# A change to a kernel

A Trainium2 kernel in raw Bass. Each change is traced through the code before it is run; then its result is given, and at the end why.

## The inputs

From the reference program:

~~~python
D_MODEL = 1024
BATCH = 1
SEQ = 256
DEPTH = 2
N_MEM = 256
XA_HEADS = 4
XA_HD = D_MODEL // XA_HEADS
W_A = D_MODEL
H_A = 8
HD_A = W_A // H_A
CONV_A = 4
C_RG = 8.0
W_B = D_MODEL // 2
POOL_WINDOWS = (2, 4, 8, 16)
G_B = len(POOL_WINDOWS)
HD_B = W_B // G_B
IN_AB = 2 * W_A + W_B
OUT_AB = W_A + W_B
CONV_C = 31
D_FF = 3 * D_MODEL
CONV_F = 3
EPS = 1e-6
N_EVEN = (DEPTH + 1) // 2
N_ODD = DEPTH // 2
DEPTH_2 = 1
HEAD_DIM = 64
BLOCK = 128
DIL_PATTERNS = ((128, 1), (512, 4), (2048, 16))
N_DIL_GROUPS = 3
DIL_HEADS_PER_GROUP = 8
DIL_HEADS = N_DIL_GROUPS * DIL_HEADS_PER_GROUP
DIL_WIDTH = DIL_HEADS * HEAD_DIM
DIL_MERGED = DIL_HEADS_PER_GROUP * HEAD_DIM
SWA_WINDOW = 128
SWA_Q_HEADS = 16
SWA_KV_HEADS = 2
SWA_Q_WIDTH = SWA_Q_HEADS * HEAD_DIM
SWA_KV_WIDTH = SWA_KV_HEADS * HEAD_DIM
IN_WIDTHS = (DIL_WIDTH, DIL_WIDTH, DIL_WIDTH, SWA_Q_WIDTH, SWA_KV_WIDTH, SWA_KV_WIDTH, D_MODEL, D_MODEL)
IN_WIDTH = sum(IN_WIDTHS)
MOE_GROUPS = 4
EXPERTS_PER_GROUP = 8
def setup_inputs(seed=0):
    out = dict(first_inputs(seed))
    for name, value in second_inputs(seed + 1).items():
        if name != "x":
            out[name + "_2"] = value
    return out
def setup_inputs(seed=0):
    import zlib
    import numpy as np
    out = dict(_drawn_inputs(seed))
    spreads = {}
    factors = {'a_gate_x_b': 8.0,
     'a_gate_a_b': 8.0,
     'c_norm': 8.501,
     'c_b_pw1': 14.597,
     'c_ln_b': 7.907,
     'c_b_pw2': 2.7,
     'xa_norm': 8.0,
     'xa_mem_norm': 6.512,
     'f_dw_b': 8.106,
     'b_group_2': 8.0,
     'b_router_2': 2.939,
     'c_dw_b': 8.0,
     'c_ln_g': 3.129}
    for name, (base, spread) in spreads.items():
        noise = np.random.default_rng([zlib.crc32(name.encode()), seed]).standard_normal(out[name].shape)
        drawn = base * np.exp(spread * noise) if base else spread * noise
        out[name] = __import__('jax').numpy.asarray(drawn.astype(out[name].dtype))
    for name, factor in factors.items():
        out[name] = (out[name] * factor).astype(out[name].dtype)
    return out
~~~

## The kernel

This version passes the check below. Parts that the changes do not touch are left out, as marked.

~~~python
from contextlib import ExitStack, contextmanager
import numpy as np
import concourse.bass as bass
from concourse import mybir
F32 = mybir.dt.float32
F32R = mybir.dt.float32r
ACT = mybir.ActivationFunctionType
ALU = mybir.AluOpType
AX = mybir.AxisListType
P = 128
T = 256
TT = T // P
D = 1024
KC = D // P
# ... lines 15 to 35 left out
AHEAD = 3
# ... lines 37 to 40 left out
PHASES = [("abin", 20), ("gk", 12), ("v0", 8), ("about", 12), ("q0", 8), ("wo0", 8),
          ("f0", 3 * FJ), ("pw1", 16), ("k1", 8), ("cw", CW), ("v1", 8), ("pw2", 8), ("q1", 8), ("wo1", 8),
          ("f1", 3 * FJ), ("win", 62), ("brd", 4), ("brs", 8), ("wout", 8), ("moe", EXPERT * NE)]
S0, _n = {}, 0
for _name, _k in PHASES:
    S0[_name] = _n
    _n += _k
NSLAB = _n
COLS = [("ab_norm", 8), ("a_conv_w", 8 * CONV_A), ("a_conv_b", 8), ("a_gate_x_b", 8), ("a_gate_a_b", 8),
# ... lines 50 to 53 left out
        ("final_norm", 8), ("g_mix", 8), ("g_ffn", 8), ("g_final", 8), ("sinks", 16), ("r_bias", 36)]
C0, _n = {}, 0
for _name, _k in COLS:
    C0[_name] = _n
    _n += _k
NCOL = _n
# ... lines 60 to 67 left out
def x_count(order, l, kind=None, h=0, qt=0):
    total = sum(X_PARTS[k] for k, _ in order)
    at = order.index((kind, h)) if kind else 0
    return total * l + sum(X_PARTS[k] for k, _ in order[:at]) + qt + 1
def x_bank(kind, h):
    order = [(k, n) for k, n in X_PE if k != "score"]
    return sum(X_PARTS[k] for k, _ in order[:order.index((kind, h))])
HEADS2 = [("d", i) for i in range(4)] + [("s", i) for i in range(8)]
NH = len(HEADS2)
def groups(m):
    return 3 if m < 4 else 1
def heads_of(m):
    kind, i = HEADS2[m]
    return (2 * i, 2 * i + 1) if kind == "d" else (i, i + 8)
def before(m):
# ... lines 83 to 90 stand in the diff
_uses("q0", "v" * 8)
_uses("x0", "".join("aa" if k == "turn" else "v" for k, _ in X_PE if k != "score"))
_uses("f0", "vv" * FJ)
_uses("pw1", "v" * 16)
_uses("k1", "v" * 8)
_uses("v1", "v" * 4)
_uses("q1", "v" * 8)
_uses("x1", "".join("aa" if k == "turn" else "v" for k, _ in X_PE if k != "score"))
# ... lines 99 to 110 left out
ACCS = {n: i for i, n in enumerate(["about", "wo0", "f0", "pw2", "wo1", "f1", "brd", "brs", "wout", "moe"])}
KB = 1024
MAP = [("raw", 48), ("wh", 16), ("wl", 16), ("x", 8), ("ah", 8), ("al", 8), ("mh", 8), ("ml", 8),
       ("yh", 12), ("yl", 12), ("arena", 46), ("konst", 6.5), ("cols", 3.25), ("tmp", 7), ("memr", 1)]
# ... lines 115 to 118 left out
def glu_slab(base, J, kind, j):
    if kind == "d":
        return base + (6 + 3 * j if j <= J - 3 else 3 * J - (J - j))
    g = 2 * j if j < 2 else 4 + 3 * (j - 2)
    return base + g + (kind == "u")
# ... lines 124 to 154 left out
class At:
    def __init__(self, base, step=0, i=None):
        self.base, self.step, self.i = base, step, i
    def __add__(self, k):
        return At(self.base + k, self.step, self.i)
    def of(self, f):
        a = f(self.base)
        if self.i is None:
            return a
        return self.i * (f(self.base + self.step) - a) + a
class Program:
    def __init__(self, eng, chain):
        self.eng, self.chain, self.count, self.last, self.before = eng, chain, {}, None, []
    def done(self, ins, sem=None):
        sem = self.chain if sem is None else sem
        if self.last is not None:
            self.before = self.before[-1:] + [(self.last, self.count[self.last.name])]
        ins.then_inc(sem, 1)
        base, k = self.count.get(sem.name, (None, 0))
        self.count[sem.name] = (base, k + 1)
        self.last = sem
    def fence(self, back=0):
        if self.last is not None:
            sem, (base, k) = self.before[-back] if back else (self.last, self.count[self.last.name])
            self.eng.wait_ge(sem, k if base is None else base + k)
    @contextmanager
    def loop(self, trips, raised, last):
        self.fence()
        before = {s.name: self.count.get(s.name, (None, 0))[1] for s in raised}
        with self.eng.Fori(0, trips) as i:
            for s, k in raised.items():
                self.count[s.name] = (i * k + before[s.name], 0)
# ... lines 187 to 193 left out
def program(nc, stream, experts, cols_in, konst_in, masks_in, x_in, mem_in, router_in, out):
    ctx = ExitStack()
    with ctx:
# ... lines 197 to 200 left out
        def S(name):
            if name not in sems:
                sems[name] = ctx.enter_context(nc.semaphore(name))
            return sems[name]
# ... lines 205 to 213 left out
        yh = sb("yh", "yh", 0, [P, 12, T], F32R)
# ... lines 215 to 217 left out
        cols = sb("cols", "cols", 0, [P, NCOL])
        ident = sb("ident", "konst", 0, [P, P])
        inv = sb("inv_count", "konst", 0.5, [P, 4, T])
        masks = sb("masks", "konst", 0.5, [P, 4, 3 * P])
# ... lines 222 to 231 left out
        shifted0 = sb("shifted0", "yh", 0, [P, EARLY_C, TURNS, T + CONV_C - TURNS + 1])
# ... lines 233 to 242 left out
        sc = sb("sc", "raw", 24, [P, 2, 2, 3, 3 * P])
# ... lines 244 to 262 left out
        ring_y = sb("ring_y", "yh", 0, [P, 6, SLAB])
# ... lines 264 to 287 left out
        rstd_b = sb("rstd_b", "tmp", 5.5, [P, T])
        sm = sb("small", "tmp", 6.5, [P, 128])
        ms, rcol, mhalf = sm[:, 0:2], sm[:, 2:4], sm[:, 4:6]
        ms_first, ms_final, r_final = sm[:, 80:82], sm[:, 82:84], sm[:, 84:86]
        both_gains = sm[:, 88:96]
        gain_squares = sb("gain_squares", "arena", 8, [P, KC, 32])
# ... lines 294 to 300 stand in the diff
        acc = [ctx.enter_context(nc.psum_tensor(f"acc{n}", [P, 512], F32)) for n in range(4)]
        def acc_of(n):
            return acc[n // 2][:, (n % 2) * T:(n % 2) * T + T]
        def wout_of(n):
            return pw[n // 2][:, (n % 2) * T:(n % 2) * T + T]
        def col(name, n=0, step=0, i=None):
            if i is None:
                return cols[:, C0[name] + n:C0[name] + n + 1]
            return cols[:, bass.ds(i * step + (C0[name] + n), 1)]
# ... lines 310 to 344 left out
        def wait_acc(eng, phase, n):
            n |= 1
            if n < KC - 1:
                eng.wait_ge(acc_full, (KC - 1) * ACCS[phase] + n + 1)
            else:
                wait_slab(eng, At(S0[phase] + dict(PHASES)[phase] - 1))
        def wait_new_x(eng, phase, c):
            eng.wait_ge(acc_out, KC * ACCS[phase] + c + 1)
# ... lines 353 to 369 left out
            period(15, None)
        def per_trip(p, i):
            return At(p, 4 if i is not None else 0, i)
        def score_bank(m, g, e):
            if m > 4:
                return pw[e]
# ... lines 376 to 381 stand in the diff
            return slice(0, P) if qt == 0 else slice(P, 3 * P)
        def sink_pair(tile, m):
            return tile.rearrange("p (e h) -> p h e", e=2)[:, m - 4, :]
        def glu_steps(J):
            trips = (J - 6) // 4
            return trips, 4 + 4 * trips
        @block.sync
        def _(sp):
            def load(s, d=None):
# ... lines 391 to 397 left out
                if b == SHORT1 + HALF:
                    sp.wait_ge(S("attn2_hi"), NH)
                src = stream[d.base] if d.i is None else \
# ... lines 401 to 442 left out
            def load_experts(m, d):
# ... lines 444 to 446 left out
                elif n == 0:
                    sp.wait_ge(S("attn2_hi"), NH)
                elif n == RAW - idle:
                    sp.wait_ge(S("mixed_lo"), KC)
                elif RAW - idle + 4 <= n < RAW + 4:
                    for slot in (n - (RAW - idle) - 4, n - (RAW - idle) - 3):
                        wait_split(sp, At(max(s for s in range(S0["moe"]) if slot_of(s) == slot)))
                elif n == RAW + 4:
                    wait_slab(sp, At(S0["moe"] - 1))
                elif n == RING - 2:
                    sp.wait_ge(S("h_turned"), 4)
                src = experts[d.base] if d.i is None else \
# ... lines 459 to 484 left out
        def _(act):
            A = Program(act, S("scalar_chain"))
            def split(s):
                if s.base >= S0["moe"] or unsplit(s.base):
                    return
                wait_raw(act, s)
                if S0["v1"] <= s.base < S0["v1"] + SPLIT:
                    wait_slab(act, s + -(SPLIT + CW))
                elif S0["q0"] <= s.base < S0["q0"] + SPLIT:
                    wait_slab(act, s + -(SPLIT + 12))
                elif s.base >= S0["gk"] + SPLIT:
                    wait_slab(act, s + -SPLIT)
                A.done(act.activation(wh[:, s.base % SPLIT, :], raw[:, slot_of(s.base), :], ACT.Copy), w_hi)
# ... lines 498 to 505 left out
            act.dma_start(cols[:], cols_in).then_inc(S("cols_in"), 16)
            act.dma_start(ident[:], konst_in[:, 0:P]).then_inc(S("const_in"), 16)
# ... lines 508 to 575 left out
            act.dma_start(masks[:], masks_in).then_inc(S("masks_in"), 16)
            def row_splits(phase):
                for n in range(dict(PHASES)[phase]):
                    split(At(S0[phase] + n + AHEAD))
            def x_exp(l, h):
                for qt in range(TT):
                    r = 2 * h + qt
                    act.wait_ge(S("cross_max"), 2 * XH * l + r + 1)
                    A.done(act.activation(prob[:, h % 2, qt, :], acc[1 + r % 3][:, 0:T], ACT.Exp,
                                          bias=nmax[:, qt:qt + 1], accum_out=den[:, qt:qt + 1]), S("cross_scalar"))
# ... lines 586 to 614 left out
            def glu(name, J):
                base = S0[name]
                def step(j, i=None):
                    def slab(kind):
                        return At(glu_slab(base, J, kind, j), 12 if i is not None else 0, i)
                    jj = At(j, 4 if i is not None else 0, i)
# ... lines 621 to 627 left out
                    if 2 <= j < J - 1:
                        split(At(slab("u").base + 1 + AHEAD, 12 if i is not None else 0, i))
                    act.wait_ge(S("ffn_hidden"), (jj + 1).of(lambda n: n + ffn0(name)))
                    A.done(act.activation(yh[:, j % 4, :], hid[:, j % 2, :], ACT.Copy), S("ffn_hid_hi"))
# ... lines 632 to 649 left out
            row_splits("wo0")
# ... lines 651 to 653 left out
            def glu_tanh(c):
                wait_emptied(act, USE0["pw1"] + 2 * c + 1)
                tb = t[2 * (c % 2) + 1][:]
                A.done(act.activation(tb, tb, ACT.Tanh, bias=hbc[:, c:c + 1], scale=0.5), S("glu_tanh"))
# ... lines 658 to 663 left out
            for c in range(KC):
                wait_slab(act, At(S0["cw"] + c))
                A.done(act.activation(cv[:, c, :], conv_acc(c)[:, 0:T], ACT.Identity, bias=col("c_dw_b", c)),
# ... lines 667 to 673 left out
            for c in range(KC):
                act.wait_ge(S("ln_scaled"), c + 1)
                A.done(act.activation(cv[:, c, :], cv[:, c, :], ACT.Silu, bias=col("c_ln_b", c),
                                      scale=col("c_ln_g", c)))
                A.fence()
                A.done(act.activation(yh[:, c, :], cv[:, c, :], ACT.Copy), S("ln_hi"))
                if c % 2 == 1:
                    split(At(S0["v1"] + 7 + c // 2))
            row_splits("pw2")
            squares(x, lambda c: wait_new_x(act, "pw2", c), "xa_norm1")
            cross(1)
            row_splits("wo1")
# ... lines 686 to 691 left out
            def turned_out2(m, g):
                act.wait_ge(S("a2_turned"), before(m) + g + 1)
                if before(m) + g >= 2:
                    act.wait_ge(S("a2_mixed"), before(m) + g - 1)
                for e in range(2):
                    A.done(act.activation(pt2[:, tile_no(m, g, e), :], turn_bank(m, e)[:, 0:3 * P], ACT.Copy), S("a2_pt"))
# ... lines 698 to 753 stand in the diff
                act.wait_ge(S("h_turned"), j + 1)
                A.done(act.activation(htok_hi[:, j // 2, 512 * (j % 2):512 * (j % 2) + 512], pw[j][:, :], ACT.Copy,
                                      scale=rcol[:, j // 2:j // 2 + 1]), S("h_turned_hi"))
            def router_exps():
                for q in range(TT):
                    act.wait_ge(S("group_max"), q + 1)
                    A.done(act.activation(rt[:, q, 4:8], lg[:, q, 0:4], ACT.Exp, bias=rt[:, q, 0:1],
                                          accum_out=rt[:, q, 1:2]))
                for q in range(TT):
                    act.wait_ge(S("expert_gap"), q + 1)
                    A.done(act.activation(rt[:, q, 2:3], rt[:, q, 3:4], ACT.Exp), S("expert_exp"))
            router_exps()
            def gather_out(j):
                act.wait_ge(S("gathered"), (j + 1).of(lambda n: n))
                k = 2 * (j.base % 4)
                A.done(act.activation(xg[:, j.base // 4 % 2, k:k + 2, :, :],
                                      pw[gather_bank(j.base)][:, :].rearrange("p (k e s) -> p k e s", k=2, e=4),
                                      ACT.Copy), S("gathered_out"))
            def y_hi(p, i, h):
                if h == 0:
                    wait_slab(act, At(gu_slab(p + 1) + 23, 96 if i is not None else 0, i) if p + 1 < PAIRS_E
                              else At(NSLAB - 1))
                A.done(act.activation(ye_hi[:, 512 * h:512 * h + 512], pw[2 + h][:, :], ACT.Copy), S("expert_out_hi"))
            def turned_out(p):
                act.wait_ge(S("hidden_turned"), (p + 1).of(lambda n: n))
                A.done(act.activation(ht[:], pw[2][:, :].rearrange("p (n s) -> p n s", n=4), ACT.Copy),
                       S("hidden_turned_out"))
            def back_out(p):
                act.wait_ge(S("slots_turned"), (p + 1).of(lambda n: n))
                A.done(act.activation(back[:, p.base % 2, :], pw[3][:, 0:T], ACT.Copy), S("slots_turned_out"))
            def period(p, i):
# ... lines 785 to 790 left out
                if p < 14:
                    gather_out(At(4 + 2 * p, 8 if i is not None else 0, i))
                    gather_out(At(5 + 2 * p, 8 if i is not None else 0, i))
                back_out(pp)
                wait_slab(act, At(gu_slab(p) + 15, 96 if i is not None else 0, i))
# ... lines 796 to 810 left out
            with act.If(over > 0):
                with act.Fori(0, NE) as i:
# ... lines 813 to 817 left out
                    for n in range(2):
                        act.activation(dense_turned[:, 2 * n:2 * n + 2, :],
                                       pw[n][:, :].rearrange("p (c t) -> p c t", c=2), ACT.Copy) \
# ... lines 821 to 823 left out
        def _(pool):
            G = Program(pool, S("pool_chain"))
            def split(s):
                if s.base >= S0["moe"] or unsplit(s.base) or split_no(s.base) % 2 == 0:
                    return
                pool.wait_ge(w_hi, s.of(lambda n: split_no(n) + 1))
                G.done(pool.tensor_tensor(wl[:, s.base % SPLIT, :], raw[:, slot_of(s.base), :],
                                          wh[:, s.base % SPLIT, :].bitcast(F32), ALU.subtract), w_lo_p)
            def splits(s, n):
                for k in range(n):
                    split(At(s + k + AHEAD))
# ... lines 835 to 925 left out
        def _(dve):
            V = Program(dve, S("vector_chain"))
            def split(s):
                if s.base >= S0["moe"] or unsplit(s.base) or split_no(s.base) % 2 == 1:
                    return
                dve.wait_ge(w_hi, s.of(lambda n: split_no(n) + 1))
                V.done(dve.tensor_tensor(wl[:, s.base % SPLIT, :], raw[:, slot_of(s.base), :],
                                         wh[:, s.base % SPLIT, :].bitcast(F32), ALU.subtract), w_lo_v)
            def splits(s, n):
                for k in range(n):
                    split(At(s + k + AHEAD))
# ... lines 937 to 963 left out
            def take_sums(phase, bias=None, sums=acc_of):
                for c in range(KC):
                    if phase != "moe":
                        wait_acc(dve, phase, c)
# ... lines 968 to 977 left out
            def col_out(name, n, dst, scale=None, by=None, slab=None):
                u = USE0[name] + n
                wait_slab(dve, At(S0[name] + (n if slab is None else slab)))
# ... lines 981 to 1026 left out
                    V.done(dve.tensor_scalar(nsink, cols[:, C0["sinks"]:C0["sinks"] + 16], -1.0, None, ALU.mult),
                           S("decay"))
# ... lines 1029 to 1248 left out
            for n in range(24):
# ... lines 1250 to 1257 left out
                if 2 <= n < 18:
                    for k in ([0, 1, 2] if n == 2 else [n] if n < 16 else []):
# ... lines 1260 to 1262 left out
                        if k % 2:
                            dve.wait_ge(S("glu_tanh"), c + 1)
                            V.done(dve.tensor_scalar(tb, tb, 0.5, 0.5, ALU.mult, ALU.add))
                            V.fence()
                            V.done(dve.scalar_tensor_tensor(hpad[:, c, CONV_C - 1:T + CONV_C - 1], ta, col("c_b_pw1", c), tb,
                                                            ALU.add, ALU.mult), S("glu_out"))
# ... lines 1269 to 1273 left out
            for c in range(KC):
                V.done(dve.scalar_tensor_tensor(cv[:, c, :], acc[0][:, 0:T], -1.0 / D, cv[:, c, :],
                                                ALU.mult, ALU.add), S("ln_centred"))
# ... lines 1277 to 1286 left out
            for c in range(KC):
                dve.wait_ge(S("ln_hi"), c + 1)
                V.done(dve.tensor_tensor(yl[:, c, :], cv[:, c, :], yh[:, c, :].bitcast(F32), ALU.subtract),
# ... lines 1290 to 1293 left out
            splits(S0["pw2"], 8)
# ... lines 1295 to 1297 left out
            splits(S0["wo1"], 8)
            take_sums("wo1")
            pair_lo_parts("f1", "f_norm1")
            final_gain = cols[:, C0["final_norm"]:C0["final_norm"] + KC]
            V.done(dve.tensor_tensor(both_gains, final_gain, cols[:, C0["g_mix"]:C0["g_mix"] + KC], ALU.mult))
# ... lines 1303 to 1308 left out
            for n in range(46):
# ... lines 1310 to 1312 left out
                if n == 0:
# ... lines 1314 to 1318 left out
                    V.done(dve.scalar_tensor_tensor(ms, ms_first, EPS, acc[1][:, 0:TT], ALU.mult, ALU.add), ms_ready)
# ... lines 1320 to 1329 left out
                for k in ([0, 1, 2] if n == 2 else [n] if n > 2 else []):
                    if k < 12:
                        col_out("win", k, q2[:, k, :], 0.125, rstd_b[:])
                    elif k < 24:
                        col_out("win", k, k2[:, k - 12, :], by=rstd_b[:])
                    elif k < 32:
                        col_out("win", k, q2[:, k - 12, :], 0.125, rstd_b[:])
                    elif k < 44:
# ... lines 1338 to 1344 left out
                    elif k == 44:
                        col_out("win", 38, k2[:, 12, :], by=rstd_b[:], slab=44)
                    elif k == 45:
# ... lines 1348 to 1352 left out
            def branch_out(phase, first, chunks=range(KC)):
                for c in chunks:
                    wait_acc(dve, phase, c)
                    V.done(dve.scalar_tensor_tensor(gt[:, first + c, :], gt[:, first + c, :], 1.0, acc_of(c),
                                                    ALU.add, ALU.mult), acc_out)
            dve.wait_ge(S("masks_in"), 16)
            def gate_out(m, k):
                for phase, n in FILLS[m][k:k + 1]:
                    wait_slab(dve, At(S0["win"] + n))
                    V.done(dve.tensor_tensor(gt[:, n - 46, :], pw[3][:, 0:T], rstd_b[:], ALU.mult), S("gate_out"))
            def ahead2(m, k):
                for phase, n in FILLS[m][k:k + 1]:
                    split(At(S0[phase] + n + AHEAD))
# ... lines 1366 to 1447 stand in the diff
                                                ALU.mult, ALU.subtract), S("mixed_lo"))
            for c in range(KC):
                branch_out("brs", 8, [c])
                V.fence()
# ... lines 1452 to 1459 stand in the diff
                V.done(dve.tensor_scalar(hf[:, c, :], x[:, c, :], col("g_ffn", c), None, ALU.mult), S("h_ready"))
            norm_parts("moe")
            norm_mean("moe")
            def each(op, sem=None):
                for q in range(TT):
                    V.fence(1)
                    V.done(op(q), sem)
            def first_of(dst, values, top, count):
                each(lambda q: dve.tensor_scalar(dst(q), values(q), top(q), None, ALU.is_equal))
                each(lambda q: dve.tensor_tensor_scan(count(q), ones[:, 0:count(q).free_size()], dst(q), 0.0,
                                                      ALU.mult, ALU.add))
# ... lines 1471 to 1485 left out
            for q in range(TT):
                V.done(dve.scalar_tensor_tensor(lg[:, q, :], acc[1][:, 64 * q:64 * q + 36], rcol[:, q:q + 1],
                                                cols[:, C0["r_bias"]:C0["r_bias"] + 36], ALU.mult, ALU.add))
            each(lambda q: dve.tensor_reduce(top(q), lg[:, q, 0:4], AX.X, ALU.max))
# ... lines 1490 to 1492 left out
            for g in range(1, 4):
                each(lambda q: dve.scalar_tensor_tensor(sel(q), lg[:, q, 4 + 8 * g:12 + 8 * g],
                                                        gmask(q)[:, g:g + 1], sel(q), ALU.mult, ALU.add))
            each(lambda q: dve.tensor_reduce(m1(q), sel(q), AX.X, ALU.max))
            first_of(f1, sel, m1, count)
            each(lambda q: dve.scalar_tensor_tensor(sel2(q), f1(q), NEG, sel(q), ALU.mult, ALU.add))
            each(lambda q: dve.tensor_reduce(m2(q), sel2(q), AX.X, ALU.max))
# ... lines 1500 to 1502 left out
            each(lambda q: dve.reciprocal(gw(q), gsum(q)))
            each(lambda q: dve.tensor_scalar(w1(q), e2(q), 1.0, None, ALU.add))
            each(lambda q: dve.reciprocal(w1(q), w1(q)))
# ... lines 1506 to 1508 left out
            each(lambda q: dve.scalar_tensor_tensor(f1(q), f2(q), w2(q), f1(q), ALU.mult, ALU.add))
# ... lines 1510 to 1520 left out
            V.done(dve.tensor_reduce(most[:], acc[2][:, TT * NE:(TT + 1) * NE], AX.X, ALU.max))
            V.fence()
            V.done(dve.tensor_scalar(overflow[:], most[:], float(CAP), None, ALU.is_gt), S("overflow_known"))
            def make_onehot(g):
                if g.base >= 2:
                    dve.wait_ge(S("slots_turned"), g.of(lambda n: 2 * n - 2))
                for q in range(TT):
                    at = place[:, q, 4 * g.base:4 * g.base + 4] if g.i is None else \
# ... lines 1529 to 1540 left out
            def period(p, i):
# ... lines 1542 to 1545 left out
                if p % 2 == 0 and p < 14:
                    make_onehot(At(p // 2 + 1, 2 if i is not None else 0, i))
# ... lines 1548 to 1592 left out
        def _(pe):
# ... lines 1594 to 1622 left out
            def col_slab(s, u, hi, lo, wait_n=None, first_ready=None):
                wait_split(pe, s)
                if wait_n is not None:
# ... lines 1626 to 1800 left out
            def glu(name, J):
# ... lines 1802 to 1804 left out
                def bank_free(j, jj, kind):
                    if j < 2:
                        return
                    pe.wait_ge(empty_v, (jj + -2).of(lambda n: v0 + 2 * n + (1 if kind == "g" else 2)))
# ... lines 1809 to 1931 left out
            for q in range(TT):
                wait_emptied(pe, u + q - 4)
                dst, slot, tk = pw[(u + q) % 4][:, 0:P], s.base % SPLIT, slice(q * P, q * P + P)
                for k in range(KC):
                    w = slice(k * P, k * P + P)
                    pe.matmul(dst, ah[:, k, tk], wh[:, slot, w], start=(k == 0), stop=False)
# ... lines 1938 to 1944 stand in the diff
                        wait_split(pe, s)
                        if n >= 47:
                            pe.wait_ge(S("gate_out"), n - 46)
                        for k in range(KC):
# ... lines 1949 to 1965 stand in the diff
                    pe.wait_ge(S("a2_pt"), 2 * before(4))
                elif 2 <= 3 * m + g and m < 4:
                    pe.wait_ge(S("a2_masked"), 2 * (3 * m + g - (2 if g == 2 else 1 if g == 0 else 3) + 1))
                elif m >= 4:
                    pe.wait_ge(S("a2_masked"), 2 * before(m))
                for qt in range(TT):
                    for e in range(2):
                        qc, kc, half = heads_at(kind, heads_of(m)[e], g)
                        last = pe.matmul(score_bank(m, g, e)[:, keys_of(qt)], q2[half:half + 64, qc, qt * P:qt * P + P],
                                         k2[half:half + 64, kc, 0:P * (qt + 1)], start=True, stop=True,
                                         skip_group_check=True)
                last.then_inc(S("a2_scores"), 1)
            def turn2(m, g):
                pe.wait_ge(S("a2_prob"), 4 * m + 4)
                if m < 4:
                    if before(m) + g:
                        pe.wait_ge(S("a2_pt"), 2 * (before(m) + g))
                else:
                    pe.wait_ge(S("attn2_lo"), m)
                    pe.wait_ge(S("gate_out"), 16)
# ... lines 1986 to 1992 stand in the diff
                pe.wait_ge(S("a2_pt"), 2 * (before(m) + g + 1))
                if g == 0 and m:
                    pe.wait_ge(S("attn2_lo"), m)
                for kt in range(TT):
                    for e in range(2):
                        va = 512 * g + 64 * heads_of(m)[e] if kind == "d" else 1536 + 64 * e
                        last = pe.matmul(pw[2][64 * e:64 * e + 64, kt * P:T], v2[:, kt, va:va + 64],
                                         pt2[:, tile_no(m, g, e), (T if kt else 0):(3 * P if kt else T)],
                                         start=(g == 0 and kt == 0), stop=(g == G_ - 1 and kt == 1), skip_group_check=True)
                last.then_inc(S("a2_mixed"), 1)
            drain(USE0["win"] + 41)
            pe.wait_ge(acc_out, KC * ACCS["brd"])
            pe.wait_ge(rstd_b_ready, NORMS["final"] + 1)
            for m in range(NH + 1):
                if m < 4:
                    scores(m, 0)
                    scores(m, 1)
                    if m:
                        turn2(m - 1, 0)
                    fill(m, 0)
                    scores(m, 2)
                    if m:
                        turn2(m - 1, 1)
                        mix2(m - 1, 0)
                    fill(m, 1)
                    if m:
                        turn2(m - 1, 2)
                        mix2(m - 1, 1)
                    fill(m, 2)
                    if m:
                        mix2(m - 1, 2)
                elif m == 4:
                    scores(m, 0)
                    fill(m, 0)
                    turn2(3, 0)
                    fill(m, 1)
                    turn2(3, 1)
                    mix2(3, 0)
# ... lines 2031 to 2047 stand in the diff
            sq_sums("moe")
            pe.wait_ge(S("router_in"), 16)
            pe.wait_ge(S("h_ready"), KC)
            for q in range(TT):
                for c in range(KC):
                    last = pe.matmul(acc[1][:, 64 * q:64 * q + 36], hf[:, c, q * P:q * P + P], rw[:, c, :],
# ... lines 2054 to 2057 left out
            pe.wait_ge(S("attn2_lo"), NH)
            for j in range(4):
                for n in range(4):
                    last = pe.transpose(pw[j][:, n * P:n * P + P],
                                        hf[:, 4 * (j % 2) + n, (j // 2) * P:(j // 2) * P + P], ident[:])
# ... lines 2063 to 2070 left out
            def gather(j):
                for n in range(2):
                    c = 2 * (j.base % 4) + n
                    for q in range(TT):
                        for part in (htok_hi, htok_lo):
                            last = pe.matmul(pw[gather_bank(j.base)][:, n * T:n * T + T],
                                             part[:, q, c * P:c * P + P], onehot[:, j.base // 4 % 2, q, :],
                                             start=(q == 0 and part is htok_hi), stop=(q == 1 and part is htok_lo))
# ... lines 2079 to 2089 left out
            def turn(p):
                pe.wait_ge(S("hidden_done"), (p + 1).of(lambda n: n))
                for c in range(DE // P):
                    last = pe.transpose(pw[2][:, c * P:c * P + P], hide[:, c * P:c * P + P], ident[:])
                last.then_inc(S("hidden_turned"), 1)
            def turn_slots(p):
                w = slice(2 * CAP * (p.base % 2), 2 * CAP * (p.base % 2) + 2 * CAP)
                hot = [onehot[:, p.base // 2 % 2, q, w].bitcast(F32) for q in range(TT)]
                for q in range(TT):
                    pe.transpose(pw[3][:, q * P:q * P + P], hot[q], ident[:])
                for q in range(TT):
                    g = gates[:, q, 2 * p.base:2 * p.base + 2] if p.i is None else \
# ... lines 2102 to 2109 left out
            def scatter(p, i):
# ... lines 2111 to 2115 left out
                for c in range(KC):
                    if ending and c % 4 == 0:
                        pe.wait_ge(S("expert_out_lo"), 2 * p + 1 + c // 4)
                    for part in (ye_hi, ye_lo):
                        last = pe.matmul(acc_of(c), part[:, c * P:c * P + P], back[:, p % 2, :],
                                         start=False, stop=(p == PAIRS_E - 1 and part is ye_lo),
# ... lines 2122 to 2125 left out
            def down(p, s0, i):
                for k in range(DE // P):
                    both(At(s0 + 2 * k, 96 if i is not None else 0, i),
                         lambda e: ht[:, k, CAP * e:CAP * e + CAP], 2, k == 0, k == DE // P - 1)
            def period(p, i):
# ... lines 2131 to 2135 left out
                for k in range(KC):
                    both(At(gu_slab(p) + 2 * k, 96 if i is not None else 0, i),
# ... lines 2138 to 2250 left out
def _layout(i):
# ... lines 2252 to 2286 left out
    cols = {"ab_norm": _channels(a["ab_norm"][0]), "a_conv_w": _taps(a["a_conv_w"][0]),
# ... lines 2288 to 2311 left out
    masks = np.empty((P, 4, 3 * P), np.float32)
# ... lines 2313 to 2335 left out
~~~

## The check

Each version is built for the chip and then run in the instruction-level simulator with its race detector on. The run must end, and the outputs must be finite and agree with the reference within bounds. A version can fail by a data race, a semaphore race, a deadlock, NaN or inf, wrong values, a read of memory that it has not written, or a refusal by the build. The simulator fills memory that was never written with NaN and refuses most reads of bytes that still belong to an earlier tile. The race detector takes semaphore waits and drains, with what follows from them, as order. Queue order serves between TensorE's matmuls and transposes, except in the row-tile case below; on another engine it does not order a compute instruction's write after an earlier compute instruction's read, whatever the distance. It also counts as data races, when nothing orders them, two engines on one PSUM bank and 32-partition quadrant, reads included; two matmuls from different row tiles of one tiling mode into one bank and quadrant; and two Pool instructions in which different Q7 cores both read or both write the same 16 partitions, the cores being counted from each operand's start partition. A wait on an engine's compute instruction covers its earlier compute instructions. Most reads of SBUF or PSUM bytes last written under another tensor's name are refused, padding included.

## Change 1, to the kernel above

~~~diff
--- before.py
+++ after.py
@@ -83,8 +83,7 @@
     return 3 * min(m, 4) + max(m - 4, 0)
 FILLS = [[("win", n) for n in range(46 + 3 * m, 49 + 3 * m)] for m in range(4)]
 FILLS += [[("win", n) for n in range(58, 62)], [("brd", 0), ("brd", 1)], [("brd", 2), ("brd", 3)]]
-FILLS += [[("brs", n)] for n in range(6)] + [[("brs", 6), ("brs", 7)]]
-FILLS[NH], FILLS[NH + 1:] = FILLS[NH] + FILLS[NH + 1], []
+FILLS += [[("brs", 0), ("brs", 1)]] + [[("brs", n)] for n in range(2, 6)] + [[("brs", 6), ("brs", 7)]]
 _uses("abin", "v" * 20)
 _uses("gk", "aavvv" * 4)
 _uses("v0", "vv")
@@ -294,7 +293,7 @@
         nmax, den, rec, esink = sm[:, 6:8], sm[:, 8:10], sm[:, 10:12], sm[:, 12:14]
         sp8, n4sp, p4sp, hbx, hba, hbc = (sm[:, 16 + 8 * n:24 + 8 * n] for n in range(6))
         nsink = sm[:, 64:80]
-        nmax4, den4, rec4, esink4 = (sm[:, 112 + 4 * n:116 + 4 * n] for n in range(4))
+        nmax4, den4, rec4, esink4 = ([sm[:, b + 4 * n:b + 4 * n + 4] for b in (112, 96)] for n in range(4))
         lam_a, lam_e, lam_z, lam_q = (sm[:, 80 + 8 * n:88 + 8 * n] for n in range(4))
         mem_rstd = sb("mem_rstd", "memr", 0, [P, T])
         pw = [ctx.enter_context(nc.psum_tensor(f"pw{n}", [P, 512], F32)) for n in range(4)]
@@ -376,6 +375,8 @@
             return acc[2 * ((g if m < 4 else 1) % 2) + e]
         def turn_bank(m, e):
             return pw[e] if m < 4 else pw[2 + e]
+        def score_group(m, g):
+            return g if m < 4 else m // 2 % 3
         def tile_no(m, g, e):
             return 2 * ((before(m) + g) % 2) + e
         def keys_of(qt):
@@ -698,56 +699,69 @@
             def exps(m, qt):
                 act.wait_ge(S("a2_max"), 2 * m + qt + 1)
                 for e in range(2):
-                    s_ap, n = sc[:, m % 2, e, 0:groups(m), keys_of(qt)], 2 * qt + e
-                    A.done(act.activation(s_ap, s_ap, ACT.Exp, bias=nmax4[:, n:n + 1], accum_out=den4[:, n:n + 1]),
-                           S("a2_exp"))
+                    g = score_group(m, 0)
+                    s_ap, n = sc[:, m % 2, e, g:g + groups(m), keys_of(qt)], 2 * qt + e
+                    A.done(act.activation(s_ap, s_ap, ACT.Exp, bias=nmax4[m % 2][:, n:n + 1],
+                                          accum_out=den4[m % 2][:, n:n + 1]), S("a2_exp"))
+            def sink_exp(m):
+                act.wait_ge(S("a2_sink"), m - 3)
+                A.done(act.activation(esink4[m % 2], esink4[m % 2], ACT.Exp), S("a2_esink"))
+            def mixed_out2(m):
+                act.wait_ge(S("a2_mixed"), before(m + 1))
+                A.done(act.activation(yh[:, m, :], pw[2][:, 0:T], ACT.Copy), S("attn2_hi"))
             def ahead2(m, k):
                 for phase, n in FILLS[m][k:k + 1]:
                     split(At(S0[phase] + n + AHEAD))
             gates_taken = 0
-            for m in range(NH + 1):
+            for m in range(5):
                 ahead2(m, 0)
-                if m < NH:
-                    if m >= 4:
-                        if m > 4:
-                            turned_out2(m - 1, 0)
-                        exps(m, 0)
-                        exps(m, 1)
-                        act.wait_ge(S("a2_sink"), m - 3)
-                        A.done(act.activation(esink4, esink4, ACT.Exp), S("a2_esink"))
-                        if m == 4:
-                            for g in range(3):
-                                turned_out2(3, g)
-                                ahead2(m, g + 1)
-                        else:
-                            ahead2(m, 1)
-                    else:
-                        if m:
-                            turned_out2(m - 1, 0)
-                        ahead2(m, 1)
-                        if m:
-                            turned_out2(m - 1, 1)
-                        exps(m, 0)
-                        ahead2(m, 2)
-                        if m:
-                            turned_out2(m - 1, 2)
-                        exps(m, 1)
+                if m == 4:
+                    exps(4, 0)
+                    exps(4, 1)
+                    sink_exp(4)
+                    for g in range(3):
+                        turned_out2(3, g)
+                        ahead2(m, g + 1)
+                    exps(5, 0)
+                    exps(5, 1)
+                    sink_exp(5)
                 else:
-                    turned_out2(m - 1, 0)
+                    if m:
+                        turned_out2(m - 1, 0)
                     ahead2(m, 1)
+                    if m:
+                        turned_out2(m - 1, 1)
+                    exps(m, 0)
                     ahead2(m, 2)
-                for _, n in FILLS[m] if m <= 4 else ():
+                    if m:
+                        turned_out2(m - 1, 2)
+                    exps(m, 1)
+                for _, n in FILLS[m]:
                     act.wait_ge(S("gate_out"), gates_taken + 1)
                     A.done(act.activation(gt[:, n - 46, :], gt[:, n - 46, :], ACT.Tanh, scale=0.5), S("mix_gates"))
                     gates_taken += 1
                 if m >= 1:
-                    act.wait_ge(S("a2_mixed"), before(m))
-                    A.done(act.activation(yh[:, m - 1, :], pw[2][:, 0:T], ACT.Copy), S("attn2_hi"))
+                    mixed_out2(m - 1)
+            for m in range(5, NH + 1):
+                turned_out2(m - 1, 0)
+                if m == NH:
+                    mixed_out2(m - 1)
+                ahead2(m, 0)
+                if m < NH:
+                    mixed_out2(m - 1)
+                if m + 1 < NH:
+                    exps(m + 1, 0)
+                    exps(m + 1, 1)
+                    sink_exp(m + 1)
+                ahead2(m, 1)
             act.dma_start(rk[:], router_in).then_inc(S("router_in"), 16)
             for c in range(KC):
                 act.wait_ge(S("mixed"), c + 1)
                 A.done(act.activation(yh[:, c, :], gt[:, c, :], ACT.Copy, scale=0.5), S("mixed_hi"))
-            row_splits("wout")
+                if c in (2, 4, 6):
+                    split(At(S0["wout"] + c // 2 - 1 + AHEAD))
+            for n in range(3, 5):
+                split(At(S0["wout"] + n + AHEAD))
             squares(x, lambda c: wait_new_x(act, "wout", c))
             act.wait_ge(rstd_ready, NORMS["moe"] + 1)
             for j in range(4):
@@ -1366,82 +1380,103 @@
             def masked(m, g):
                 kind = HEADS2[m][0]
                 dve.wait_ge(S("a2_scores"), before(m) + g + 1)
-                if m >= 2:
+                if 2 <= m < 6:
                     dve.wait_ge(S("a2_turned"), before(m - 1))
+                elif m >= 10:
+                    dve.wait_ge(S("a2_turned"), before(m - 5))
                 for e in range(2):
                     h = heads_of(m)[e]
                     slope = SLOPES_DIL[8 * g + h] if kind == "d" else SLOPES_SWA[h]
-                    V.done(dve.scalar_tensor_tensor(sc[:, m % 2, e, g, :], masks[:, g if kind == "d" else 3, :], -slope,
+                    V.done(dve.scalar_tensor_tensor(sc[:, m % 2, e, score_group(m, g), :], masks[:, g if kind == "d" else 3, :], -slope,
                                                     score_bank(m, g, e)[:, 0:3 * P], ALU.mult, ALU.add), S("a2_masked"))
             def row_max(m, qt):
-                n2 = nmax4[:, 2 * qt:2 * qt + 2]
+                n2 = nmax4[m % 2][:, 2 * qt:2 * qt + 2]
                 V.fence()
                 if m < 4:
                     V.done(dve.tensor_reduce(n2, sc[:, m % 2, :, :, keys_of(qt)], AX.XY, ALU.max, negate=True), S("a2_max"))
                 else:
-                    V.done(dve.tensor_reduce(n2, sc[:, m % 2, :, 0, keys_of(qt)], AX.X, ALU.max, negate=True))
+                    V.done(dve.tensor_reduce(n2, sc[:, m % 2, :, score_group(m, 0), keys_of(qt)], AX.X, ALU.max,
+                                             negate=True))
                     V.fence()
                     V.done(dve.tensor_tensor(n2, n2, sink_pair(nsink, m), ALU.min), S("a2_max"))
             def scaled(m, lo, hi):
                 for n in range(lo, hi):
-                    s_ap = sc[:, m % 2, n % 2, 0:groups(m), keys_of(n // 2)]
-                    V.done(dve.tensor_scalar(s_ap, s_ap, rec4[:, n:n + 1], None, ALU.mult), S("a2_prob"))
+                    g = score_group(m, 0)
+                    s_ap = sc[:, m % 2, n % 2, g:g + groups(m), keys_of(n // 2)]
+                    V.done(dve.tensor_scalar(s_ap, s_ap, rec4[m % 2][:, n:n + 1], None, ALU.mult), S("a2_prob"))
             def mix_lo(m):
                 dve.wait_ge(S("attn2_hi"), m + 1)
                 V.done(dve.tensor_tensor(yl[:, m, :], pw[2][:, 0:T], yh[:, m, :].bitcast(F32), ALU.subtract),
                        S("attn2_lo"))
+            def scores_taken(m):
+                masked(m, 0)
+                if m == 4:
+                    gate_out(m, 0)
+                row_max(m, 0)
+                row_max(m, 1)
+                V.fence()
+                for qt in range(TT):
+                    V.done(dve.tensor_tensor(esink4[m % 2][:, 2 * qt:2 * qt + 2], nmax4[m % 2][:, 2 * qt:2 * qt + 2],
+                                             sink_pair(cols[:, C0["sinks"]:C0["sinks"] + 16], m), ALU.add),
+                           S("a2_sink") if qt else None)
+            def probabilities(m):
+                dve.wait_ge(S("a2_exp"), 4 * m + 4)
+                dve.wait_ge(S("a2_esink"), m - 3)
+                V.fence()
+                V.done(dve.tensor_tensor(den4[m % 2], den4[m % 2], esink4[m % 2], ALU.add))
+                V.fence()
+                V.done(dve.reciprocal(rec4[m % 2], den4[m % 2]))
+                V.fence()
+                scaled(m, 0, 4)
             wait_split(dve, At(SHORT0 - 1))
-            for m in range(NH + 1):
+            for m in range(4):
                 ahead2(m, 0)
-                if m < 4:
-                    masked(m, 0)
-                    masked(m, 1)
-                    gate_out(m, 0)
-                    masked(m, 2)
-                    row_max(m, 0)
-                    ahead2(m, 1)
-                    row_max(m, 1)
+                masked(m, 0)
+                masked(m, 1)
+                gate_out(m, 0)
+                masked(m, 2)
+                row_max(m, 0)
+                ahead2(m, 1)
+                if m == 0:
                     gate_out(m, 1)
-                    for qt in range(TT):
-                        dve.wait_ge(S("a2_exp"), 4 * m + 2 * qt + 2)
-                        V.done(dve.reciprocal(rec4[:, 2 * qt:2 * qt + 2], den4[:, 2 * qt:2 * qt + 2]))
-                        V.fence()
-                        scaled(m, 2 * qt, 2 * qt + 2)
-                        if qt == 0:
-                            ahead2(m, 2)
-                    gate_out(m, 2)
-                elif m < NH:
-                    masked(m, 0)
-                    row_max(m, 0)
-                    row_max(m, 1)
+                row_max(m, 1)
+                if m:
+                    gate_out(m, 1)
+                for qt in range(TT):
+                    dve.wait_ge(S("a2_exp"), 4 * m + 2 * qt + 2)
+                    V.done(dve.reciprocal(rec4[m % 2][:, 2 * qt:2 * qt + 2], den4[m % 2][:, 2 * qt:2 * qt + 2]))
                     V.fence()
-                    for qt in range(TT):
-                        V.done(dve.tensor_tensor(esink4[:, 2 * qt:2 * qt + 2], nmax4[:, 2 * qt:2 * qt + 2],
-                                                 sink_pair(cols[:, C0["sinks"]:C0["sinks"] + 16], m), ALU.add),
-                               S("a2_sink") if qt else None)
-                    if m == 7:
-                        dve.wait_ge(S("mix_gates"), 16)
-                        branch_out("brd", 0)
-                    if m == 4:
-                        gate_out(m, 0)
-                    dve.wait_ge(S("a2_exp"), 4 * m + 4)
-                    dve.wait_ge(S("a2_esink"), m - 3)
-                    V.done(dve.tensor_tensor(den4, den4, esink4, ALU.add))
-                    V.fence()
-                    V.done(dve.reciprocal(rec4, den4))
-                    V.fence()
-                    scaled(m, 0, 4)
-                    if m == 4:
-                        for k in range(1, 4):
-                            ahead2(m, k)
-                            gate_out(m, k)
-                    else:
-                        ahead2(m, 1)
-                else:
-                    ahead2(m, 1)
-                    ahead2(m, 2)
+                    scaled(m, 2 * qt, 2 * qt + 2)
+                    if qt == 0:
+                        ahead2(m, 2)
+                gate_out(m, 2)
                 if m >= 1:
                     mix_lo(m - 1)
+            ahead2(4, 0)
+            scores_taken(4)
+            probabilities(4)
+            for n in (1, 2):
+                ahead2(4, n)
+                gate_out(4, n)
+            ahead2(4, 3)
+            scores_taken(5)
+            gate_out(4, 3)
+            mix_lo(3)
+            for m in range(5, NH):
+                if m == 7:
+                    dve.wait_ge(S("mix_gates"), 16)
+                    branch_out("brd", 0, range(4))
+                if m + 1 < NH:
+                    scores_taken(m + 1)
+                if m == 7:
+                    branch_out("brd", 0, range(4, KC))
+                probabilities(m)
+                mix_lo(m - 1)
+                ahead2(m, 0)
+                ahead2(m, 1)
+            mix_lo(NH - 1)
+            ahead2(NH, 0)
+            ahead2(NH, 1)
             def mixed_low(c):
                 dve.wait_ge(S("mixed_hi"), c + 1)
                 V.done(dve.scalar_tensor_tensor(yl[:, c, :], gt[:, c, :], 0.5, yh[:, c, :].bitcast(F32),
@@ -1452,8 +1487,10 @@
                 V.done(dve.tensor_tensor(gt[:, c, :], gt[:, c, :], gt[:, 8 + c, :], ALU.add), S("mixed"))
                 if c:
                     mixed_low(c - 1)
+                if c in (3, 5, 7):
+                    split(At(S0["wout"] + c // 2 - 1 + AHEAD))
             mixed_low(KC - 1)
-            splits(S0["wout"], 8)
+            splits(S0["wout"] + 3, 2)
             take_sums("wout", None, wout_of)
             V.fence()
             for c in range(KC):
@@ -1938,7 +1975,7 @@
                     pe.matmul(dst, ah[:, k, tk], wl[:, slot, w], start=False, stop=False)
                     last = pe.matmul(dst, al[:, k, tk], wh[:, slot, w], start=False, stop=(k == KC - 1))
             last.then_inc(slab_done, 1)
-            def fill(m, k):
+            def fill(m, k, inside=None):
                 for phase, n in FILLS[m][k:k + 1]:
                     if phase == "win":
                         s = At(S0["win"] + n)
@@ -1949,17 +1986,19 @@
                             last = tile3(pw[3][:, 0:T], s, k, ah[:, k, :], al[:, k, :], k == 0, k == KC - 1)
                         last.then_inc(slab_done, 1)
                     else:
-                        branch_slab(phase, n)
-            def branch_slab(phase, n):
+                        branch_slab(phase, n, inside)
+            def branch_slab(phase, n, inside=None):
                 if n == 0 and phase == "brd":
                     pe.wait_ge(acc_out, KC * ACCS[phase])
                     pe.wait_ge(S("a2_masked"), 2 * before(5))
                 pe.wait_ge(S("attn2_lo"), n + (5 if phase == "brs" else 1))
                 def taken(c):
-                    if c % 2 == 0:
+                    if phase == "brs" and n == 0 and c % 2 == 0:
                         pe.wait_ge(acc_out, KC * (ACCS["brs"] - 1) + c + 2)
+                    if c == 3 and inside is not None:
+                        inside()
                 row_slab(At(S0[phase] + n), n + (4 if phase == "brs" else 0), n == 0,
-                         n == dict(PHASES)[phase] - 1, free=taken if phase == "brs" and n == 0 else None)
+                         n == dict(PHASES)[phase] - 1, free=taken)
             def scores(m, g):
                 kind = HEADS2[m][0]
                 if m == 5:
@@ -1986,7 +2025,8 @@
                 for e in range(2):
                     for n in range(3):
                         last = pe.transpose(turn_bank(m, e)[:, n * P:n * P + P],
-                                            sc[:, m % 2, e, g, n * P:n * P + P], ident[:])
+                                            sc[:, m % 2, e, score_group(m, g), n * P:n * P + P],
+                                            ident[:])
                 last.then_inc(S("a2_turned"), 1)
             def mix2(m, g):
                 kind, G_ = HEADS2[m][0], groups(m)
@@ -2031,17 +2071,19 @@
                     fill(m, 2)
                     turn2(3, 2)
                     mix2(3, 1)
+                    scores(5, 0)
                     fill(m, 3)
                     mix2(3, 2)
+                elif m == 5:
+                    scores(6, 0)
+                    fill(m, 0, lambda: turn2(4, 0))
+                    fill(m, 1, lambda: mix2(4, 0))
                 else:
-                    if m < NH:
-                        scores(m, 0)
+                    if m + 1 < NH:
+                        scores(m + 1, 0)
                     turn2(m - 1, 0)
-                    if m != 7:
-                        fill(m, 0)
-                    mix2(m - 1, 0)
-                    fill(m, 0 if m == 7 else 1)
-            fill(NH, 2)
+                    fill(m, 0, lambda: mix2(m - 1, 0))
+                    fill(m, 1)
             for n in range(KC):
                 pe.wait_ge(S("mixed_lo"), n + 1)
                 row_slab(At(S0["wout"] + n), n, n == 0, n == KC - 1, wout_of)
~~~

### Trace

1. The diff, in order.
- `FILLS`: index 7 becomes brs 0,1; 8 to 11 become brs 2 to 5; 12 becomes brs 6,7. Length is 7+1+4+1 = 13.
- `nmax4, den4, rec4, esink4`: two copies, at `small` columns 112–127 (even m) and 96–111 (odd m).
- `score_group`: a sliding-window head uses third m//2%3 of `sc[:, m%2]`.
- ACT: loop reordered, `sink_exp`, `mixed_out2`, wout splits moved into the mixing loop.
- DVE: new wait in `masked`, `scores_taken`, `probabilities`, one head ahead.
- DVE mixing loop: wout splits interleaved.
- PE: `inside` callback in `fill`/`branch_slab`, scores issued one head earlier.

2. Small columns. Do 96–111 collide? `lam_z` is 96:104 and `lam_q` 104:112, in the same tensor `small`. `both_gains` is 88:96, `ms_first`, `ms_final` and `r_final` lie in 80–85, and `nsink` ends at 80. Only the lam columns overlap, and their names place them in the early recurrence; their uses are in unprinted lines. `rec4`, `den4` and `nmax4` are each written before being read, and `accum_out` was already rewritten per head without clearing.

3. `sc` slots. m=4,5 use third 2; 6,7 third 0; 8,9 third 1; 10,11 third 2. `before(m)` gives 9, 12, 13, 14 for m = 3, 4, 5, 6.
- m=4 overwrites `sc[0,:,2]` of head 2 and waits `a2_turned` 9, which is all of heads 0–2.
- m=5 overwrites head 3 and waits 12.
- m=6 and 8 reuse head 2's thirds 0 and 1, covered by the wait for 9; m=7 and 9 reuse head 3's, covered by 12.
- m=10 reuses head 4's third and waits `before(5)` = 13; m=11 reuses head 5's and waits 14.

Dropping the wait for m=6..9 is therefore harmless. `exps`, `scaled` and `turn2` all use the same `score_group`.

4. Two-copy hazards. May `exps(m)` overwrite `den4[m%2]` before `probabilities(m-2)` has read it? It waits `a2_max` 2m+qt+1, raised in `scores_taken(m)`, which DVE issues after `probabilities(m-2)`; the wait covers earlier DVE work. May `row_max(m)` overwrite `nmax4` still read by `exps(m-2)`? DVE has waited `a2_exp` 4(m-2)+4 by then. The same-engine write after read on `esink4` and `rec4` is separated by `V.fence()` in `row_max`, in `scores_taken` and in `probabilities`. ACT's write of `esink4` is ordered by `a2_esink` m-3, one increment per head.

5. m=0: `gate_out(0,1)` now precedes `row_max(0,1)`. It needs slab win 47. PE reaches `fill(0,1)` after `scores(0,2)`, which waits `a2_masked` 2, and `fill` waits `gate_out` 1. Both come earlier on DVE. No cycle.

6. m=4 by hand.
- PE `scores(4)`: `a2_masked` 24; fill win58.
- DVE: masked(4), `gate_out` 13, row_max. ACT exps(4), sink_exp(4); DVE probabilities(4).
- PE turn2(3,0), fill 59; ACT turned_out2(3,0), split brd0 (slab 58 done by position). DVE split, `gate_out` 14.
- PE turn2(3,1) needs `a2_pt` 20; mix2(3,0); fill 60 needs `gate_out` 14; turn2(3,2) needs `a2_pt` 22.
- PE `scores(5,0)` waits `a2_pt` 24. ACT's turned_out2(3,2) needs `a2_turned` 12 and `a2_mixed` 10, both issued before. It closes; pw[0], pw[1] are also drained of the transposes.
- DVE ahead2(4,3) waits for ACT's split of brd2, which waits for slab 60: done. scores_taken(5) then has `a2_scores` 14.
- fill 61 needs `gate_out` 15, given by `gate_out(4,2)`. `gate_out(4,3)` precedes `mix_lo(3)`; ACT's last Tanh wants 16 before `mixed_out2(3)`. Right order.

7. Score banks one head early: is pw[e] overwritten while DVE reads it? `scores(6)` waits `a2_masked` 2*14 = 28, so masked(5) is done; likewise `scores(9)` waits 34, masked(8). The turn banks there are pw[2], pw[3], so no engine shares pw[0], pw[1]. brd 0 writes acc only after `a2_masked` 26, past masked(4).

8. m=5. Inside brd0, `turn2(4)` waits `a2_prob` 20, `attn2_lo` 4, `gate_out` 16: all before DVE's loop. Inside brd1, `mix2(4)` waits `a2_pt` 26. ACT turned_out2(4) precedes; its split of brd3 waits slab win61, already done. `mixed_out2(4)` waits 13. pw[2] passes from transpose to mix through `a2_pt`, then to the next transpose through `attn2_lo`.

9. m=7, the riskiest for deadlock. PE scores(8) needs `a2_masked` 32 (masked(7), DVE loop 6). turn2(6) needs `a2_prob` 28 and `attn2_lo` 6, also loop 6. brs0 at c=0 and 2 needs brd sums 0–3; DVE supplies them by `branch_out("brd", 0, range(4))` before scores_taken(8). At c=3 mix2(6) runs; c=4 needs chunks 4,5, given by the second `branch_out`, before `probabilities(7)`. That needs `a2_exp` 32, from exps(7) in ACT loop 6. brs1 needs `attn2_lo` 6. ACT's ahead2(7,1) splits brs4 after brs0: after exps(8), acyclic. The two branch_out calls still add eight.

10. Tail. m=8: brs2 needs `attn2_lo` 7, as does turn2(7). m=12: turn2(11) needs 11; inside brs6 mix2(11); ACT mixed_out2(11) precedes its splits; brs7 needs 12 from `mix_lo(NH-1)`. All split indices run in order: brs3,4 at m=7, brs5,6,7, wout0 at m=8–11, wout1,2 at m=12.

11. wout splits. ACT c=2,4,6 gives wout3,4,5, then 6,7; DVE c=3,5,7 gives the same, then `splits(S0["wout"] + 3, 2)` gives 6,7. The removed extra calls were expert slabs, returned at once. ACT's split of wout4 at c=4 waits for wout0, needing `mixed_lo` 1, which DVE gave at c=1; wout5 at c=6 waits for wout1, `mixed_lo` 2. DVE's `w_hi` waits follow the ACT splits. No cycle.

12. `inside` relies on `row_slab` calling `free(c)` for every c; its body is left out. The old `if c % 2 == 0` implies odd c are passed. The interleaved transposes and mixes write pw[2] and pw[3], while brd and brs accumulate in acc, so `first_mm` in one bank, whose zero region the Trainium skill's PSUM page limits to that bank, cannot clear the other's bits.

13. Weighing. No fault was found. The riskiest access is the early `scores(m+1)` into pw[e], closed by `pe.wait_ge(S("a2_masked"), 2 * before(m))` and, for m=5, by the `a2_pt` wait. The left-out `row_slab` and Pool splits remain a modest risk. The forecast is a pass.

Verdict before the run: it passes the check (chance of passing: 85 in 100).

### Result

The version passed the check. It also gave the right result on a Trainium2 chip.

## Why change 1 passed

A near version failed with a data race:

~~~text
RaceCondition: Single-core race (core 0)
READ(sc_87) without proper synchronization with prior op WRITE(sc_87) which is DVE instruction #1048, but this READ is only synchronized with DVE instructions through #1047.
Prior Instruction I-6207 : DVE TensorScalarPtr wait:S[a2_scores]>=15 out=[dt.float32@sc_87_set:[[4608, 128], [1, 384]]] in=[dt.float32@masks_65_set+1152:[[1536, 128], [1, 384]], -0.3535533905932738, dt.float32@pw0_set:[[512, 128], [1, 384]]] op0=AluOpType.mult reverse0=False op1=AluOpType.add reverse1=False apply_transpose=False is_tensor_scalar_addr=False is_scalar_tensor_tensor=True is_tensor_tensor_scan=False negate_second_output=False  update:S[a2_masked]++1
[cut]
~~~

From that version to this one:

~~~diff
--- before.py
+++ after.py
@@ -2026,5 +2026,6 @@
                     for n in range(3):
                         last = pe.transpose(turn_bank(m, e)[:, n * P:n * P + P],
-                                            sc[:, m % 2, e, g, n * P:n * P + P], ident[:])
+                                            sc[:, m % 2, e, score_group(m, g), n * P:n * P + P],
+                                            ident[:])
                 last.then_inc(S("a2_turned"), 1)
             def mix2(m, g):
~~~

The easiest place to break is the copy of scores that each sliding-window head keeps in `sc`. With `scores(m + 1, 0)` issued a head early, DVE runs `masked(m + 1)` while the probabilities of head m - 1, which has the same parity, may still await transposing. Heads of one parity are two apart, and `score_group` (`g if m < 4 else m // 2 % 3`) gives them different thirds: head 4 third 2, head 6 third 0, head 8 third 1, head 10 third 2. This holds only if the transpose reads the third that `masked` wrote: `sc[:, m % 2, e, score_group(m, g), n * P:n * P + P]`. When third 2 comes round at head 10, `dve.wait_ge(S("a2_turned"), before(m - 5))` waits for 13, which includes head 4's transposes.

The near version read `g`, which is 0 there. The message's prior write waits `a2_scores` 15, that is before(6)+1, and its output has no offset: `masked(6)`, e = 0, slot 0, third 0. The reader is not printed, but the only lines that differ are the transposes' read in `turn2`, and the counts fit `turn2(4, 0)`, whose `attn2_lo` 4 comes from `mix_lo(3)`, printed just before `masked(6)` in DVE order. That fits synchronization through #1047 only. The message decides it: a read not ordered with that write. Third 0 would also not hold head 4's probabilities; the outcome of that is not run. Before the change, head 4 and later wrote and read third 0, and `masked` waited `before(m - 1)`.

The trace in hindsight. The forecast was right. Step 3 decided it: it listed the thirds, recounted the waits 9, 12, 13 and 14, and noted that `turn2` uses `score_group` too; the near run fails on exactly that use. Step 13 picked the early scores into `pw[e]` as riskiest instead, though that risk is also closed by the two waits it names. Step 12 rests on the left-out body of `row_slab`, step 2 on left-out uses of the overlapping columns, and steps 6, 8, 9 and 11 on the unprinted value of `SPLIT`. The pass settles these for the simulated run, and the correct chip result is reported separately.

To carry over. When a change rotates a buffer's slot per head so that the next head can be written early, check that every reader, the transposes included, uses the same slot function, and that the wait on reuse covers the last reader of that slot.
